# A change to a kernel

A Trainium2 kernel in raw Bass. Each change is traced through the code before it is run; then its result is given, and at the end why.

## The inputs

From the reference program:

~~~python
D_MODEL = 1024
BATCH = 1
SEQ = 256
DEPTH = 1
GDN_HEADS = 4
GDN_HEAD_DIM = 128
MLSTM_HEADS = 4
MLSTM_HEAD_DIM = 128
GDN_W = GDN_HEADS * GDN_HEAD_DIM
MLSTM_W = MLSTM_HEADS * MLSTM_HEAD_DIM
CONV_WIDTH = 4
GDN_CHUNK = 64
MLSTM_CHUNK = 64
PROJ_SIZES = (3 * GDN_W, GDN_W, GDN_HEADS, GDN_HEADS,
              2 * MLSTM_W, MLSTM_W, MLSTM_W, MLSTM_HEADS, MLSTM_HEADS)
PROJ_DIM = sum(PROJ_SIZES)
MEM_TOKENS = 256
XA_HEADS = 4
XA_HEAD_DIM = D_MODEL // XA_HEADS
PEER_HEADS = 8
PEER_N_KEYS = 128
PEER_N_EXPERTS = PEER_N_KEYS * PEER_N_KEYS
PEER_TOPK = 16
PEER_HALF = 128
PEER_QUERY_DIM = 2 * PEER_HALF
PEER_BLOCK = 128
NORM_EPS = 1e-6
DEPTH_2 = 2
N_A_LAYERS = DEPTH_2 // 2
N_B_LAYERS = DEPTH_2 - N_A_LAYERS
DN_ALPHA = (2.0 * DEPTH_2) ** 0.25
DN_BETA = (8.0 * DEPTH_2) ** -0.25
LN_EPS = 1e-5
FFN_DIM = int(math.ceil(8 * D_MODEL / 3 / 256)) * 256
SGU_HIDDEN = 4 * D_MODEL
SGU_HALF = SGU_HIDDEN // 2
SGU_GROUPS = 8
SGU_GROUP_DIM = SGU_HALF // SGU_GROUPS
def setup_inputs(seed=0):
    out = dict(first_inputs(seed))
    for name, value in second_inputs(seed + 1).items():
        if name != "x":
            out[name + "_2"] = value
    return out
def setup_inputs(seed=0):
    import zlib
    import numpy as np
    out = dict(_drawn_inputs(seed))
    spreads = {}
    factors = {'norm_mix_w': 5.847,
     'gdn_norm_w': 8.0,
     'mlstm_i_bias': 23.307,
     'mlstm_norm_w': 54.413,
     'norm_xa_w': 8.0,
     'norm_mem_w': 8.0,
     'norm_ffn_w': 64.0,
     'norm_final_w': 24.575,
     'rel_table_2': 3.962,
     'sgu_ln_g_2': 8.0,
     'sgu_ln_b_2': 51.489,
     'sgu_b_s_2': 4.709,
     'cmp_b1_2': 24.497}
    for name, (base, spread) in spreads.items():
        noise = np.random.default_rng([zlib.crc32(name.encode()), seed]).standard_normal(out[name].shape)
        drawn = base * np.exp(spread * noise) if base else spread * noise
        out[name] = jnp.asarray(drawn.astype(out[name].dtype))
    for name, factor in factors.items():
        out[name] = (out[name] * factor).astype(out[name].dtype)
    return out
~~~

## The kernel

This version passes the check below. Parts that the changes do not touch are left out, as marked.

~~~python
from contextlib import ExitStack, contextmanager
import numpy as np
import concourse.bass as bass
from concourse import mybir
F32 = mybir.dt.float32
U32 = mybir.dt.uint32
F32R = mybir.dt.float32r
ALU = mybir.AluOpType
ACT = mybir.ActivationFunctionType
AX_X = mybir.AxisListType.X
P = 128
D = 1024
SEQ = 256
TILES = SEQ // P
DC = D // P
COLS = 256
SLOT = DC * COLS
RING = 3
BUFFERS = 3
# ... lines 20 to 23 left out
HD = 128
CHUNK = 64
NCHUNK = SEQ // CHUNK
GW = HEADS * HD
# ... lines 28 to 30 left out
KEYS = 128
# ... lines 32 to 81 left out
class Signals:
    def __init__(self, nc, ctx, size):
        self.pools = [[ctx.enter_context(nc.semaphore(f"stage_{'even' if n == 0 else 'odd'}_{m}"))
                       for m in range(size)] for n in range(2)]
        self.stage = 0
        self.taken = 0
    def new(self):
        self.taken += 1
        return self.pools[self.stage % 2][self.taken - 1]
    def next_stage(self):
        self.stage += 1
        self.taken = 0
# ... lines 94 to 97 left out
class Weights:
    def __init__(self, ring, loaded, used):
        self.ring, self.loaded, self.used = ring, loaded, used
        self.segments = []
        self.count = 0
        self.issued = 0
        self.taken = 0
        self.hold = 1 << 30
# ... lines 106 to 113 left out
    def slot(self, g):
        return self.ring[:, g % RING, :]
# ... lines 116 to 128 left out
    def issue(self, sp, end):
        end = min(end, self.count)
        while self.issued < end:
            g = self.issued
            start, units, sources = [s for s in self.segments if s[0] <= g][-1]
            per = len(sources)
            body = RING // per
            u, k = divmod(g - start, per)
            last = min(start + units * per, end)
            turns = (last - g) // RING
            if k == 0 and per == RING and turns >= 3 and g >= RING:
                with sp.Fori(0, turns) as i:
                    for b in range(body):
                        for kk in range(per):
                            at = g + b * per + kk
                            self._one(sp, at, sources[kk], u + b + body * i, at // RING + i)
                self.issued += turns * RING
            else:
                self._one(sp, g, sources[k], u, g // RING)
                self.issued += 1
class Split:
    def __init__(self, k, ctx, name, shape):
        self.hi = k.sb(ctx, name + "_hi", shape, F32R)
        self.lo = k.sb(ctx, name + "_lo", shape, F32R)
    def at(self, *index):
        return self.hi[index], self.lo[index]
class Splitter:
    def __init__(self, k, ctx, g0, buffers=BUFFERS):
        self.k, self.g0, self.buffers = k, g0, buffers
        self.parts = k.split_parts
        if self.parts is None:
            self.parts = k.sb(ctx, "split_slots", [P, buffers, 2, SLOT], F32R)
        self.begun = 1 if k.begun == g0 else 0
        self.before = k.before
        self.high_done = k.sig.new()
        self.eaten = k.sig.new()
    def buffer(self, n):
        return (self.g0 + n) % self.buffers
    def high(self, act, n, i=0, per=0):
# ... lines 168 to 170 left out
        act.wait_ge(self.k.w.loaded[g % RING], 16 * (g // RING + per // RING * i + 1))
        if n >= self.buffers:
            act.wait_ge(self.eaten, n - self.buffers + 1 + per * i)
        elif self.before:
            act.wait_ge(*self.before.splits_eaten)
        for half in range(2):
            p = slice(half * SLOT // 2, (half + 1) * SLOT // 2)
            act.activation(self.parts[:, b, 0, p], self.k.w.slot(g)[:, p], ACT.Copy).then_inc(self.high_done, 1)
    def low(self, dve, n, i=0, per=0):
        if n < self.begun:
            return
        g, b = self.g0 + n, self.buffer(n)
        for half in range(2):
            p = slice(half * SLOT // 2, (half + 1) * SLOT // 2)
            dve.wait_ge(self.high_done, 2 * (n - self.begun) + half + 1 + 2 * per * i)
            ins = dve.tensor_tensor(self.parts[:, b, 1, p], self.k.w.slot(g)[:, p], self.parts[:, b, 0, p].bitcast(F32),
                                    ALU.subtract)
        ins.then_inc(self.k.w.used[g % RING], 1)
    def ready(self, pe, n, i=0, per=0):
        g = self.g0 + n
        pe.wait_ge(self.k.w.used[g % RING], g // RING + per // RING * i + 1)
    def panel(self, n):
        return [self.parts[:, self.buffer(n), q, :].rearrange("p (c n) -> p c n", c=DC) for q in range(2)]
    def rows(self, n):
        return [self.parts[:, self.buffer(n), q, :].rearrange("p (r n) -> p r n", r=2) for q in range(2)]
# ... lines 196 to 203 stand in the diff
    def highs(self, act):
        for half in range(2):
            self.high(act, half)
    def lows(self, dve):
        for half in range(2):
# ... lines 209 to 221 stand in the diff
    def __init__(self, splits_eaten, highed=None, written=None, banks_read=(), parts=None, turn=None):
        self.splits_eaten, self.highed, self.written, self.banks_read = splits_eaten, highed, written, banks_read
        self.parts, self.turn = parts, turn
        self.waited = 0
    def rows_high(self, pe):
        for signal, value in self.banks_read:
            pe.wait_ge(signal, value)
        if self.highed:
            pe.wait_ge(*self.highed)
    def rows_low(self, pe):
        if self.written:
            pe.wait_ge(*self.written)
    def part(self, pe, m, i):
        if m == 0 and i == 0:
            for signal, value in self.banks_read:
                pe.wait_ge(signal, value)
        value = self.parts(m, i)
        if value > self.waited:
            self.waited = value
            pe.wait_ge(self.written[0], value)
def high_first(pe, before, out, operands, x_on_right):
    started = []
    def banks():
# ... lines 245 to 288 left out
def passes(pe, out, left, right, start, stop):
    (lh, ll), (rh, rl) = left, right
    pe.matmul(out, lh, rh, start=start, stop=False)
    pe.matmul(out, lh, rl, start=False, stop=False)
    return pe.matmul(out, ll, rh, start=False, stop=stop)
def split_high(act, dst, src, scale=1.0):
    return act.activation(dst, src, ACT.Copy, scale=scale)
def split_low(dve, dst, src, hi, scale=1.0):
    return dve.scalar_tensor_tensor(dst, src, scale, hi.bitcast(F32), ALU.mult, ALU.subtract)
class Program:
    def __init__(self, nc, ctx, a):
        self.nc, self.ctx, self.a = nc, ctx, a
        self.names = {}
        self.split_parts = None
        self.begun = None
        self.open = None
        self.before = None
        self.gains_free = None
        self.sig = Signals(nc, ctx, 68)
        ring = self.sb(ctx, "ring", [P, RING, SLOT])
        loaded = [ctx.enter_context(nc.semaphore(f"slot_loaded_{r}")) for r in range(RING)]
        used = [ctx.enter_context(nc.semaphore(f"slot_used_{r}")) for r in range(RING)]
        self.w = Weights(ring, loaded, used)
        self.x = self.sb(ctx, "x_natural", [P, TILES, D])
        self.xT = Split(self, ctx, "x_transposed", [P, DC, SEQ])
        self.ident = self.sb(ctx, "ident", [P, P])
# ... lines 315 to 320 stand in the diff
        self.bias_spread = ctx.enter_context(nc.semaphore("bias_spread"))
        self.table_landed = ctx.enter_context(nc.semaphore("bias_table_landed"))
        self.masks_landed = ctx.enter_context(nc.semaphore("masks_landed"))
        self.boot = ctx.enter_context(nc.semaphore("booted"))
        self.psum = ctx.enter_context(nc.psum_tensor("banks", [P, 8, 512], F32))
    def sb(self, ctx, name, shape, dt=F32):
        self.names[name] = self.names.get(name, 0) + 1
        if self.names[name] > 1:
# ... lines 329 to 337 stand in the diff
    def joined_stages(self):
        self.sig.next_stage()
        with self.nc.Block() as block:
            self.open, self.before = block, None
            @block.gpsimd
# ... lines 343 to 354 left out
    def stream(self, sp):
        self.w.issue(sp, min(self.w.taken + RING, self.w.hold))
# ... lines 357 to 362 left out
def use_slot(pe, k, g, turn=None):
    pe.wait_ge(k.w.loaded[g % RING], 16 * ((g // RING if turn is None else turn) + 1))
def used_slot(engine, k, g, turn=None):
    engine.wait_ge(k.w.used[g % RING], (g // RING if turn is None else turn) + 1)
def linker(engine, step):
    count = [0]
    def link(ins):
        count[0] += 1
        ins.then_inc(step, 1)
        engine.wait_ge(step, count[0])
    return link
# ... lines 374 to 377 left out
class Begun:
    def __init__(self, k):
        self.x_landed = [k.sig.new() for _ in range(TILES)]
        self.ident_landed, self.gain_landed, self.cols_landed, self.ones_landed, self.zeroed = (k.sig.new() for _ in range(5))
        self.high, self.written = (k.sig.new() for _ in range(2))
def begin_program(k, begun, gain, bias, padded):
# ... lines 384 to 386 left out
    def _(sp):
        for i in range(TILES):
            sp.dma_start(k.x[:, i, :], a["x"][0][i * P:(i + 1) * P, :]).then_inc(begun.x_landed[i], 16)
        sp.dma_start(gain, a["norm_mix_w"].partition_broadcast(P).rearrange("p a d -> p (a d)")).then_inc(begun.gain_landed, 16)
        k.w.issue(sp, RING)
        sp.dma_start(k.cols[:, :], a["parameter_columns"]).then_inc(begun.cols_landed, 16)
        sp.dma_start(k.ones[:, :], consts[:, C_ONES, :]).then_inc(begun.ones_landed, 16)
    @block.scalar
    def _(act):
        act.dma_start(k.ident[:, :], consts[:, C_IDENT, :]).then_inc(begun.ident_landed, 16)
    @block.vector
    def _(dve):
        dve.memset(k.eps[:, 0:1], EPS).then_inc(k.boot, 1)
        dve.memset(k.eps[:, 1:2], LN_EPS).then_inc(k.boot, 1)
        dve.memset(padded[:, :, 0:3], 0.0).then_inc(begun.zeroed, 1)
        dve.memset(bias.table[32:33, :], NEG).then_inc(begun.zeroed, 1)
COL_MIX, COL_XA, COL_MEM, COL_FFN, COL_CONV, COL_B1 = 0, 8, 16, 24, 32, 112
def turn_chunks(pe, k, src, tile, ready, first=0, normed=None, own=range(8)):
    for c in own:
        if normed is not None and c % 4 == 0:
            pe.wait_ge(normed, 2 * tile + c // 4 + 1)
        ins = pe.transpose(k.psum[:, first + 2 * tile + c // 4, c % 4 * P:(c % 4 + 1) * P], src[:, c * P:(c + 1) * P],
# ... lines 409 to 417 stand in the diff
    warm = k.sb(ctx, "unused_root", [P, 1])
    squared, rooted, recip, normed, banks = (k.sig.new() for _ in range(5))
    highs, lows = split_turned(k, 4, k.xT, banks, begun.high, begun.written)
    begin = Beginning(k)
    @block.scalar
    def _(act):
        act.wait_ge(k.boot, 2)
        act.activation(warm[:, :], k.eps[:, 0:1], ACT.Sqrt)
        for i in range(TILES):
            act.wait_ge(begun.x_landed[i], 16)
            act.activation(xn[:, i, :], k.x[:, i, :], ACT.Square, accum_out=stat[:, 0, i:i + 1]).then_inc(squared, 1)
            act.wait_ge(squared, i + 1)
            act.activation(stat[:, 1, i:i + 1], stat[:, 0, i:i + 1], ACT.Sqrt, bias=k.eps[:, 0:1], scale=1.0 / D
                           ).then_inc(rooted, 1)
        highs(act, 0, 2)
        begin.highs(act)
        highs(act, 2, 4)
    @block.vector
    def _(dve):
        for i in range(TILES):
            dve.wait_ge(rooted, i + 1)
            dve.reciprocal(stat[:, 2, i:i + 1], stat[:, 1, i:i + 1]).then_inc(recip, 1)
            if i == 0:
                dve.wait_ge(begun.gain_landed, 16)
            dve.wait_ge(recip, i + 1)
            for n in range(2):
                own = slice(n * D // 2, (n + 1) * D // 2)
                dve.scalar_tensor_tensor(xn[:, i, own], k.x[:, i, own], stat[:, 2, i:i + 1], gain[:, own],
                                         ALU.mult, ALU.mult).then_inc(normed, 1)
# ... lines 447 to 458 left out
def split_turned(k, first, dst, banks, high, written):
    def highs(act, at=0, end=4):
        for b in range(at, end):
            act.wait_ge(banks, b + 1)
            split_high(act, dst.hi[bank_part(b)], bank4(k, first + b)).then_inc(high, 1)
    def lows(dve, at=0, end=4):
        for b in range(at, end):
            dve.wait_ge(high, b + 1)
            split_low(dve, dst.lo[bank_part(b)], bank4(k, first + b), dst.hi[bank_part(b)]).then_inc(written, 1)
    return highs, lows
def split_banks(k, first, dst, banks, high, written):
    def highs(act):
        for b in range(4):
            act.wait_ge(banks, b + 1)
            split_high(act, dst.hi[:, 2 * b:2 * b + 2, :], bank2(k, first + b)).then_inc(high, 1)
    def lows(dve):
        for b in range(4):
            dve.wait_ge(high, b + 1)
            split_low(dve, dst.lo[:, 2 * b:2 * b + 2, :], bank2(k, first + b), dst.hi[:, 2 * b:2 * b + 2, :]
                      ).then_inc(written, 1)
# ... lines 479 to 481 left out
def panels(k, items, small=None, along=None):
# ... lines 483 to 485 left out
    with ExitStack() as ctx, k.stage() as block:
# ... lines 487 to 534 left out
        def _(act):
# ... lines 536 to 545 left out
            for m in range(len(items)):
                if m + BUFFERS < len(items):
                    split.high(act, m + BUFFERS)
                if m in by_act:
                    func, scale = items[m][3], items[m][4]
# ... lines 551 to 622 left out
        own = slice(i * P, (i + 1) * P)
        for half in range(2):
# ... lines 625 to 632 left out
        added = k.sig.new()
# ... lines 634 to 661 left out
        sq = k.sb(ctx, "qk_squares", [P, 8, SEQ])
# ... lines 663 to 672 left out
        tapped, shaped, squared, sums, rooted, inverted, normed, scaled, gates_landed, expd, logs, cums, turned, copied, gstep = \
# ... lines 674 to 932 left out
        diag, low, up, rowexp, A, Y, W, X = (mats(n) for n in
            ("gc_diagonal", "decay_low", "decay_up", "row_exp", "A", "AtW", "inv_T", "inv"))
# ... lines 935 to 937 left out
        vs, ps, acts, pools, picked, multiplied, squared, Ys, updated = (k.sig.new() for _ in range(9))
# ... lines 939 to 1107 left out
        S = [k.sb(ctx, f"gdn_state_{n}", [P, HEADS, HD]) for n in range(2)]
        C = [k.sb(ctx, f"mlstm_state_{n}", [P, HEADS, V1]) for n in range(2)]
        vnew = k.sb(ctx, "v_new", [P, HEADS, HD])
        gain = k.sb(ctx, "head_gains", [P, HD + GW])
        vs, ps, acts, pools, landed, gained, panel_done, panel_read = (k.sig.new() for _ in range(8))
# ... lines 1113 to 1116 left out
        read, squares, gates = (s.go, s.mh), (diag, work), (s.z, s.mo)
# ... lines 1118 to 1122 left out
        def quad(bank, p=slice(0, P)):
            return k.psum[p, bank, :].rearrange("p (h d) -> p h d", h=HEADS)
        def two(bank, p=slice(0, P)):
# ... lines 1126 to 1234 left out
            def low(f):
                split.low(dve, f)
# ... lines 1237 to 1442 left out
def mixer_output(k, s, dst, gains):
    with ExitStack() as ctx, k.stage() as block:
        banks, high, written = (k.sig.new() for _ in range(3))
        gains_landed = k.sig.new()
        highs, lows = split_turned(k, 4, dst, banks, high, written)
        begin = Beginning(k)
# ... lines 1449 to 1470 left out
        k.before = Before((written, 4), (high, 4), (written, 4), parts=lambda m, i: 2 * i + m // 2 + 1)
    return gains_landed, 32
class PositionBias:
    def __init__(self, k, ctx):
        self.table = k.sb(ctx, "relative_table", [33, NH])
        self.onehot = k.sb(ctx, "bucket_onehot", [33, DISTS])
        self.rows = k.sb(ctx, "bias_by_distance", [NH, DISTS])
class MixerState:
    def __init__(self, k, ctx):
        def sb(name, shape):
            return k.sb(ctx, name, shape)
# ... lines 1482 to 1513 left out
def attend_memory(k, qT, kT, v):
    DH = D // HEADS
    scale = DH ** -0.5
    with ExitStack() as ctx, k.stage() as block:
# ... lines 1518 to 1520 left out
        scored, maxed, negated, expd, recip, scaled, turned, copied, mixed, high, written = (k.sig.new() for _ in range(11))
        highs, lows = split_banks(k, 4, k.xT, mixed, high, written)
        begin, before = Beginning(k), k.before
# ... lines 1524 to 1527 left out
        def _(pe):
# ... lines 1529 to 1543 left out
            for h in range(HEADS):
                pe.wait_ge(copied, h + 1)
                for half in range(2):
                    for m in range(2):
                        lo = h * DH + half * P
# ... lines 1549 to 1552 left out
        def _(dve):
# ... lines 1554 to 1558 left out
            for h in range(HEADS):
                dve.wait_ge(expd, 2 * (h + 1))
                dve.reciprocal(c[:, 3, 2 * h:2 * h + 2], c[:, 2, 2 * h:2 * h + 2]).then_inc(recip, 1)
                dve.wait_ge(recip, h + 1)
# ... lines 1563 to 1567 left out
        def _(act):
            act.wait_ge(*before.splits_eaten)
            begin.highs(act)
            for e in range(PAIRS):
                h, i = e // 2, e % 2
                act.wait_ge(negated, h + 1)
                act.activation(prob[:, e, :], k.psum[:, h, i * SEQ:(i + 1) * SEQ], ACT.Exp, bias=c[:, 1, e:e + 1],
                               scale=scale, accum_out=c[:, 2, e:e + 1]).then_inc(expd, 1)
            for h in range(HEADS):
                act.wait_ge(turned, h + 1)
                act.activation(probT[:, h, :, :], bank2(k, 4 + h), ACT.Copy).then_inc(copied, 1)
            highs(act)
        k.idle_pool(block)
        k.before = Before((written, 4), (high, 4), (written, 4), parts=lambda m, i: m + 1)
# ... lines 1582 to 1584 left out
def peer(k):
    with ExitStack() as ctx:
        room = ExpertRoom(k, ctx)
        k.split_parts = room.splits
        k.w.hold = k.w.taken + PEER_HEADS
        pick_and_run_experts(k, room)
        k.split_parts = None
    k.w.hold = 1 << 30
class ExpertRoom:
    def __init__(self, k, ctx):
        with ExitStack() as early:
# ... lines 1596 to 1601 stand in the diff
    def __init__(self, k, ctx):
        def sb(name, *shape, dt=F32):
            return k.sb(ctx, name, [P, *shape], dt)
        self.qT = sb("peer_q_T", HALVES, SEQ)
        self.keysT = sb("sub_keys_T", HALVES, KEYS)
        self.score = sb("key_scores", PEER_HEADS, 4, KEYS)
        self.rest = sb("scores_without_top", 4, KEYS)
        self.top = sb("top_scores", PEER_HEADS, 4, TOPK)
        self.topi = sb("top_keys_int", PEER_HEADS, 4, TOPK, dt=U32)
        self.topf = sb("top_keys", PEER_HEADS, 4, TOPK)
        self.cand = sb("candidates", TILES, TOPK, TOPK)
        self.crest = sb("candidates_without_top", TILES, TOPK * TOPK)
        self.best = sb("best", TILES, PEER_HEADS, TOPK)
        self.pos = sb("best_position", PEER_HEADS, TILES, TOPK, dt=U32)
        self.ab = sb("position_parts_int", TILES, 2, TOPK, dt=U32)
        self.abf = sb("position_parts", TILES, 2, TOPK)
        self.hit = [sb(f"position_hits_{b}", 4, TOPK, TOPK) for b in range(2)]
        self.picked = sb("picked_row_and_column", 4, PICKS)
        self.gate = sb("picked_gates", TILES, PICKS)
        self.col = sb("gate_sums", 2, TILES * PEER_HEADS)
class ExpertTiles:
    def __init__(self, k, ctx, g0):
        self.k, self.g0 = k, g0
        self.tables = [k.a["peer_u"], k.a["peer_v"][0].rearrange("(i j) d -> j i d", j=KEYS)]
        self.sixths = k.w.ring[:, :, :].rearrange("p r (f n) -> p (r f) n", f=2)
        self.hi = k.sb(ctx, "expert_hi", [P, 2, D], F32R)
        self.lo = k.sb(ctx, "expert_lo", [P, 2, D], F32R)
        self.high_done, self.low_done, self.eaten = (k.sig.new() for _ in range(3))
        self.first = 2 * ((g0 + PEER_HEADS) % RING)
# ... lines 1631 to 1634 left out
    def halves(self, n, half):
        own = slice(half * D // 2, (half + 1) * D // 2)
        return self.hi[:, n % 2, own], self.lo[:, n % 2, own]
# ... lines 1638 to 1645 left out
    def high(self, act, n, half):
        if half == 0:
            act.wait_ge(self.k.expert_landed[n % 6], 16 * (n // 6 + 1))
        if n >= 2:
            act.wait_ge(self.eaten, 2 * (n - 2) + half + 1)
        split_high(act, self.halves(n, half)[0], self.landing(n, half)).then_inc(self.high_done, 1)
    def low(self, dve, n, half):
        dve.wait_ge(self.high_done, 2 * n + half + 1)
        hi, lo = self.halves(n, half)
        split_low(dve, lo, self.landing(n, half), hi).then_inc(self.low_done, 1)
DEPTH = 47
FILL_FROM = 2
SLOT_LOWS = {(0, 1): 4, (1, 0): 5, (1, 7): 6, (1, 14): 7}
# ... lines 1659 to 1661 left out
LAST_SCATTER = KEYS - 4
# ... lines 1663 to 1667 left out
def pick_and_run_experts(k, room):
    g0 = k.w.take(PEER_HEADS)
    with ExitStack() as ctx, k.stage() as block:
        split = Splitter(k, ctx, g0)
        r = room.picks
        tiles = ExpertTiles(k, ctx, g0)
        acts = room.acts
        numbers = k.sb(ctx, "key_numbers", [P, KEYS])
        picksT = k.sb(ctx, "picks_T", [P, 3, SEQ])
        gelu = k.sb(ctx, "gelu", [P, 2, SEQ])
        with ExitStack() as early:
# ... lines 1679 to 1684 stand in the diff
        @block.sync
        def _(sp):
            sp.dma_start(numbers[:, :], k.a["constants"][:, C_IOTA * P:(C_IOTA + 1) * P]).then_inc(numbered, 16)
            sp.dma_start(r.keysT[:, :, :], k.a["peer_sub_keys"].rearrange("d (m n) -> d m n", n=KEYS)).then_inc(landed, 16)
# ... lines 1689 to 1694 stand in the diff
        def _(pe):
            def panel(m):
                if m >= 4:
                    pe.wait_ge(q_copied, m - 3)
                split.ready(pe, m)
                wh, wl = split.panel(m)
                for j in range(2):
                    own = slice(j * P, (j + 1) * P)
                    for c in range(DC):
                        ins = passes(pe, k.psum[:, m % 4, j * SEQ:(j + 1) * SEQ], (wh[:, c, own], wl[:, c, own]),
                                     k.xT.at(slice(0, P), c), c == 0, c == DC - 1)
                ins.then_inc(split.eaten, 1)
# ... lines 1707 to 1716 left out
            def u_products(m):
                if m >= 2:
                    pe.wait_ge(gelus, m - 1)
                for half in range(2):
                    pe.wait_ge(tiles.low_done, 2 * m + half + 1)
                    hi, lo = (part.rearrange("p (c n) -> p c n", c=DC // 2) for part in tiles.halves(m, half))
# ... lines 1723 to 1726 left out
                    ins.then_inc(tiles.eaten, 1)
            def turn_picks():
                pe.wait_ge(reduced, PEER_HEADS)
                for i in range(TILES):
                    for s in range(2):
                        at = (2 * s + i) * P
                        ins = pe.transpose(k.psum[:, 4, at:at + P], r.picked[:, 2 * i + s, :], k.ident[:, :])
                ins.then_inc(turned, 1)
                pe.wait_ge(vs, 5)
                for i in range(TILES):
                    ins = pe.transpose(k.psum[:, 5, i * P:(i + 1) * P], r.gate[:, i, :], k.ident[:, :])
                ins.then_inc(turned, 1)
            def scatter(g):
                pe.wait_ge(onehots, (GROUP + 1) * (g + 1))
                if g >= 4:
                    pe.wait_ge(multiplied, g - 3)
                for q in range(GROUP):
# ... lines 1744 to 1749 stand in the diff
                    pe.wait_ge(multiplied, GROUPS)
# ... lines 1751 to 1761 stand in the diff
            pe.wait_ge(landed, 16)
            for h in range(PEER_HEADS):
                scores(h)
                if h + 2 < PEER_HEADS:
                    panel(h + 2)
            for m in range(KEYS):
                u_products(m)
                if m == DEPTH + 1:
# ... lines 1770 to 1777 stand in the diff
                split.finished(act, m)
                act.activation(r.qT[:, 2 * m:2 * m + 2, :], bank2(k, m % 4), ACT.Copy).then_inc(q_copied, 1)
            def scores(h):
                act.wait_ge(scored, h + 1)
                act.activation(r.score[:, h, :, :], k.psum[:, 4 + h % 2, :].rearrange("p (a n) -> p a n", a=4),
                               ACT.Copy).then_inc(score_copied, 1)
            def activate(m):
                act.wait_ge(tiles.eaten, 2 * m + 2)
# ... lines 1786 to 1790 left out
                if seen < SEQ:
                    ins = act.activation(acts[:, m, seen:], product(m)[:, seen:], ACT.Gelu)
                ins.then_inc(gelus, 1)
            def place(g, done):
                act.wait_ge(made, g + 1)
                src = k.psum[:, g % 4, :].rearrange("p (q m) -> p m q", q=GROUP)
                act.activation(acts[:, done:, GROUP * g:GROUP * (g + 1)], src[:, done:, :], ACT.Copy).then_inc(placed, 1)
            def weights_high(m):
                if m >= 4:
                    act.wait_ge(tiles.eaten, 2 * KEYS + 2 * (m - 4) + 2)
                split_high(act, weighted[:, m % 4, 0, :], acts[:, m, :]).then_inc(w_high, 1)
# ... lines 1802 to 1813 left out
            for m in range(KEYS):
                tiles.high(act, m + 2, 0)
                activate(m)
                tiles.high(act, m + 2, 1)
                if m == DEPTH - 2:
                    act.wait_ge(vs, 2)
                    act.activation(r.gate[:, :, :].rearrange("p i n -> p (i n)"),
                                   r.best[:, :, :, :].rearrange("p i h n -> p (i h n)"), ACT.Exp).then_inc(expd, 1)
                if m == DEPTH + 1:
                    act.wait_ge(turned, 1)
                    act.activation(picksT[:, 0:2, :], bank2(k, 4), ACT.Copy).then_inc(copied, 1)
# ... lines 1825 to 1827 left out
            act.wait_ge(gated, KEYS - 1 - FIRST_SCATTER)
            for m in range(2):
                weights_high(m)
            for m in range(KEYS):
                if m + 2 < KEYS:
# ... lines 1833 to 1838 stand in the diff
            for h in range(PEER_HEADS):
                pool.wait_ge(hits, h + 1)
                part = r.hit[h % 2][:, :, :, :]
                pool.tensor_tensor(part, part, r.topf[:, h, :, :].unsqueeze(2).broadcast_to([P, 4, TOPK, TOPK]),
                                   ALU.mult).then_inc(chosen, 1)
        @block.vector
        def _(dve):
            done = [0]
            lows = [0]
            def fill(upto):
                if lows[0] < upto:
                    tiles.low(dve, lows[0] // 2, lows[0] % 2)
                    lows[0] += 1
# ... lines 1852 to 1926 left out
            for h in range(PEER_HEADS):
                most = 0 if h < FILL_FROM else 4 + per_head * (h - FILL_FROM)
                pauses = [0]
                def between():
                    slot = SLOT_LOWS.get((h, pauses[0]))
# ... lines 1932 to 1959 left out
            for m in range(FIRST_SCATTER, KEYS):
# ... lines 1961 to 1968 left out
                    multiply(g, m + 1)
            for m in range(2):
                weights_low(m)
            for m in range(KEYS):
                if m + 2 < KEYS:
# ... lines 1974 to 2022 stand in the diff
    sp.dma_start(gains[:, 1, :], k.a["ln_b_2"][layer, n].partition_broadcast(P)).then_inc(landed, 16)
class PostNorm:
    def __init__(self, k, ctx, split, gains, which, slots, final=False, squares=None, last=False):
        self.last = last
        self.k, self.split, self.gains, self.which, self.slots = k, split, gains, which, slots
        self.sq = k.sb(ctx, "centred_squares", [P, TILES, D]) if squares is None else squares
        self.stat = k.sb(ctx, "norm_stats", [P, 6, TILES])
        (self.gains_landed, self.tile_done, self.summed, self.negated, self.squared, self.rooted, self.recip, self.gained,
         self.normed, self.banks, self.highed, self.written) = (k.sig.new() for _ in range(12))
        self.begin = None if final else Beginning(k)
        self.gains_free = k.gains_free
        self.free = slots - BUFFERS
        self.halves = [slice(n * D // 2, (n + 1) * D // 2) for n in range(2)]
# ... lines 2036 to 2039 left out
    def store(self, sp):
        k = self.k
        sp.wait_ge(self.gains_landed, 32)
        if not self.begin:
            for i in range(TILES):
                sp.wait_ge(self.normed, 2 * i + 2)
                sp.dma_start(k.a["out"][0][i * P:(i + 1) * P, :], k.x[:, i, :]).then_inc(k.stored, 16)
            sp.wait_ge(k.stored, 16 * TILES)
    def low(self, dve, b):
        dst = self.k.xT
        dve.wait_ge(self.highed, b + 1)
        split_low(dve, dst.lo[bank_part(b)], bank4(self.k, 4 + b), dst.hi[bank_part(b)]).then_inc(self.written, 1)
    def high(self, act, b):
        act.wait_ge(self.banks, b + 1)
        split_high(act, self.k.xT.hi[bank_part(b)], bank4(self.k, 4 + b)).then_inc(self.highed, 1)
    def vector(self, dve):
        k, gains, stat = self.k, self.gains, self.stat
# ... lines 2057 to 2059 left out
        for i in range(TILES):
            x = k.x[:, i, :]
            dve.wait_ge(self.tile_done, i + 1)
            dve.scalar_tensor_tensor(x, x, DN_ALPHA, accumulated(k, i), ALU.mult, ALU.add,
                                     accum_out=stat[:, 0, i:i + 1]).then_inc(self.summed, 1)
# ... lines 2065 to 2079 left out
    def scalar(self, act):
        k, stat = self.k, self.stat
# ... lines 2082 to 2085 left out
        for i in range(TILES):
# ... lines 2087 to 2090 left out
            act.activation(self.sq[:, i, :], k.x[:, i, :], ACT.Square, bias=stat[:, 1, i:i + 1],
                           accum_out=stat[:, 2, i:i + 1]).then_inc(self.squared, 1)
            act.wait_ge(self.squared, i + 1)
            act.activation(stat[:, 3, i:i + 1], stat[:, 2, i:i + 1], ACT.Sqrt, bias=k.eps[:, 1:2],
                           scale=1.0 / D).then_inc(self.rooted, 1)
# ... lines 2096 to 2098 left out
    def ends(self):
        self.k.before = Before((self.tile_done, TILES), (self.highed, 4), (self.written, 4), ((self.written, 1),),
                               turn=self.turn_last)
        self.k.gains_free = self.normed
    def turn_last(self, pe, chunks):
        turn_chunks(pe, self.k, self.k.x[:, 1, :], 1, self.banks, 4, self.normed, chunks)
# ... lines 2105 to 2116 left out
    own = slice(i * P, (i + 1) * P)
    for half in range(2):
        cols = slice(half * 512, (half + 1) * 512)
        ins = passes(pe, k.psum[:, 2 * i + half, :], (aT[0][:, own], aT[1][:, own]), (w[0][:, cols], w[1][:, cols]),
                     start, stop)
# ... lines 2122 to 2165 left out
class RmsNorm:
    def __init__(self, k, ctx, split, gain, gain_landed, slots, begin):
        self.k, self.split, self.gain, self.gain_landed = k, split, gain, gain_landed
        self.xn = k.sb(ctx, "normed_rows", [P, TILES, D])
        self.stat = k.sb(ctx, "row_stats", [P, 3, TILES])
        self.warm = k.sb(ctx, "unused_root", [P, 1])
        (self.tile_done, self.added, self.squared, self.rooted, self.recip, self.normed, self.banks, self.highed,
         self.written) = (k.sig.new() for _ in range(9))
        self.begin = Beginning(k) if begin else None
        self.free = slots - BUFFERS
    def low(self, dve, b):
        dst = self.k.xT
        dve.wait_ge(self.highed, b + 1)
        split_low(dve, dst.lo[bank_part(b)], bank4(self.k, 4 + b), dst.hi[bank_part(b)]).then_inc(self.written, 1)
# ... lines 2180 to 2182 left out
    def vector(self, dve):
        k, stat = self.k, self.stat
# ... lines 2185 to 2187 left out
        def scale(i):
# ... lines 2189 to 2205 left out
    def scalar(self, act):
        k, stat = self.k, self.stat
        def squares(i):
# ... lines 2209 to 2222 left out
    def turn_last(self, pe, chunks):
        turn_chunks(pe, self.k, self.xn[:, 1, :], 1, self.banks, 4, self.normed, chunks)
# ... lines 2225 to 2233 left out
    def ends(self):
        self.k.before = Before((self.tile_done, TILES), (self.highed, 4), (self.written, 4), ((self.written, 1),),
                               turn=self.turn_last)
# ... lines 2237 to 2288 left out
        silus, gated, highs, lows = (k.sig.new() for _ in range(4))
# ... lines 2290 to 2395 left out
            def low(u, i):
                dve.wait_ge(highs, u + 1 + TURN * i)
                split_low(dve, hidden.lo[:, u % 2, :, :], act_out[:, u % 2, :, :], hidden.hi[:, u % 2, :, :]).then_inc(lows, 1)
# ... lines 2399 to 2415 left out
GATED = SGU_HALF // COLS
# ... lines 2417 to 2431 left out
        parts = k.sb(ctx, "sgu_part_stats", [P, TILES, GATED, 6])
        stat = k.sb(ctx, "sgu_stats", [P, TILES, 4])
# ... lines 2434 to 2620 left out
    def __init__(self, k, ctx):
        self.k_sel = k.sb(ctx, "k_sel_T", [P, KVG, SEQ])
        self.k_win = k.sb(ctx, "k_win_T", [P, KVG, SEQ])
        self.v_sel = k.sb(ctx, "v_sel", [P, TILES, KVG * HDIM])
        self.v_win = k.sb(ctx, "v_win", [P, TILES, KVG * HDIM])
        self.k_cmp = k.sb(ctx, "k_cmp_T", [P, KVG, 16])
        self.v_cmp = k.sb(ctx, "v_cmp", [16, KVG, HDIM])
        self.bias = k.sb(ctx, "position_bias", [P, NH, BIAS_W])
class CompressEnd:
    def __init__(self, k, ctx, s):
        self.k, self.s = k, s
        self.sums = k.sb(ctx, "cmp_hidden_sums", [KVG * NCMP, 2, COLS])
        self.hid = k.sb(ctx, "cmp_hidden", [P, 2, 2, KVG * NCMP])
        self.w2 = k.sb(ctx, "cmp_w2", [P, 2, 2, HDIM])
        self.half = [slice(0, HDIM), slice(HDIM, P)]
# ... lines 2636 to 2685 left out
        landed, panel_read, paired, blocked, summed, copied = (k.sig.new() for _ in range(6))
        half = [slice(0, HDIM), slice(HDIM, P)]
# ... lines 2688 to 2772 left out
        k.before = Before((split.eaten, SLOTS_KV), banks_read=((panel_read, SLOTS_KV), (summed, 2), (copied, 16)))
# ... lines 2774 to 2779 left out
def query_and_attend(k, s, qT, gates):
# ... lines 2781 to 2783 left out
    with ExitStack() as ctx, k.stage() as block:
# ... lines 2785 to 2800 left out
        landed, scored, biased, negmax, expd, vs, weighed, turned, copied, outs, high, written = \
            (k.sig.new() for _ in range(12))
        begin = Beginning(k)
# ... lines 2804 to 2812 left out
        def queries(pe, m, halves=range(2)):
# ... lines 2814 to 2853 left out
        def turn(pe, h):
# ... lines 2855 to 3008 left out
        def _(act):
            def exps(q):
                b = q % 3
                for i, scored_of, done in ((1, second, 1), (0, first, 2)):
                    act.wait_ge(negmax, 3 * q + done)
                    for hh in range(2):
                        for branch in range(2):
                            act.activation(scored_of[b][:, hh, branch, :], scored_of[b][:, hh, branch, :], ACT.Exp,
                                           bias=c[b][:, 0, hh, i, branch + 1:branch + 2],
                                           accum_out=c[b][:, 1, hh, i, branch + 1:branch + 2])
                act.wait_ge(negmax, 3 * q + 3)
                for hh in range(2):
                    for i in range(TILES):
                        ins = act.activation(cs[b][:, hh, i, 0:NCMP], cs[b][:, hh, i, 0:NCMP], ACT.Exp,
                                             bias=c[b][:, 0, hh, i, 0:1])
                ins.then_inc(expd, 1)
            def copy(h):
# ... lines 3026 to 3031 left out
                act.activation(flat(pT_last[b][:, :, :]), k.psum[:, 5, 0:B], ACT.Copy).then_inc(copied, 1)
                act.activation(cT[b][0:NCMP, :], k.psum[0:NCMP, 5, B:2 * B], ACT.Copy).then_inc(copied, 1)
            def output(j):
                act.wait_ge(outs, j + 1)
                split_high(act, k.xT.hi[:, j, :], k.psum[:, 6 + j % 2, 0:SEQ]).then_inc(high, 1)
            def queries_out(m):
                split.finished(act, m)
                act.activation(qT[:, 2 * m:2 * m + 2, :], bank2(k, 7), ACT.Copy, scale=HDIM ** -0.5).then_inc(odd_read, 1)
# ... lines 3040 to 3043 left out
            split_high(act, narrows.hi[:, :, :], narrow[:, :, :]).then_inc(narrow_high, 1)
# ... lines 3045 to 3047 left out
            for n in range(NH // 2 + 3):
# ... lines 3049 to 3053 left out
                if n == 0:
                    queries_out(1)
                    act.wait_ge(gates_turned, 1)
                    act.activation(gates[:, :, :], k.psum[:, 5, SEQ:SEQ + TILES * WIDTH].rearrange("p (i n) -> p i n", i=TILES),
                                   ACT.Copy).then_inc(narrow_read, 1)
                if n == 3:
                    queries_out(3)
                if n == NH // 2:
                    begin.highs(act)
                if n >= 3:
                    output(n - 3)
        k.idle_pool(block)
        k.before = Before((written, NH // 2), (high, NH // 2), (written, NH // 2), ((copied, 3 * NH),),
# ... lines 3067 to 3074 stand in the diff
            spatial_gating(k, gains)
        s = SharedKV(k, ctx)
        with ExitStack() as inner, k.joined_stages():
            end = CompressEnd(k, inner, s)
            swiglu(k, gains, 2)
            shared_kv(k, s, end)
# ... lines 3081 to 3130 left out
def mixer_and_memory(k):
    with ExitStack() as ctx:
        s = MixerState(k, ctx)
        with ExitStack() as core:
            bias = PositionBias(k, core)
            memT = Split(k, core, "memory_T", [P, DC, SEQ])
            with ExitStack() as inner:
# ... lines 3138 to 3140 left out
                gain, xn = rows[:, 0:D], rows[:, D:3 * D].rearrange("p (i d) -> p i d", i=TILES)
# ... lines 3142 to 3150 left out
        with ExitStack() as inner:
# ... lines 3152 to 3154 left out
            with k.joined_stages():
                landed = mixer_output(k, s, k.xT, gains)
# ... lines 3157 to 3198 left out
~~~

## The check

Each version is built for the chip and then run in the instruction-level simulator with its race detector on. The run must end, and the outputs must be finite and agree with the reference within bounds. A version can fail by a data race, a semaphore race, a deadlock, NaN or inf, wrong values, a read of memory that it has not written, or a refusal by the build. The simulator fills memory that was never written with NaN and refuses most reads of bytes that still belong to an earlier tile.

## Change 1, to the kernel above

~~~diff
--- before.py
+++ after.py
@@ -196,8 +196,8 @@
     def finished(self, engine, n, i=0, per=0):
         engine.wait_ge(self.eaten, n + 1 + per * i)
 class Beginning:
-    def __init__(self, k):
-        self.k, self.g = k, k.w.taken
+    def __init__(self, k, parts=None):
+        self.k, self.g, self.parts = k, k.w.taken, parts
         self.b = self.g % BUFFERS
         k.begun = self.g
         self.high_done = k.sig.new()
@@ -209,13 +209,15 @@
             self.low(dve, half)
     def high(self, act, half):
         k, p = self.k, slice(half * SLOT // 2, (half + 1) * SLOT // 2)
+        parts = k.split_parts if self.parts is None else self.parts
         act.wait_ge(k.w.loaded[self.g % RING], 16 * (self.g // RING + 1))
-        act.activation(k.split_parts[:, self.b, 0, p], k.w.slot(self.g)[:, p], ACT.Copy).then_inc(self.high_done, 1)
+        act.activation(parts[:, self.b, 0, p], k.w.slot(self.g)[:, p], ACT.Copy).then_inc(self.high_done, 1)
     def low(self, dve, half):
         k, p = self.k, slice(half * SLOT // 2, (half + 1) * SLOT // 2)
+        parts = k.split_parts if self.parts is None else self.parts
         dve.wait_ge(self.high_done, half + 1)
-        ins = dve.tensor_tensor(k.split_parts[:, self.b, 1, p], k.w.slot(self.g)[:, p],
-                                k.split_parts[:, self.b, 0, p].bitcast(F32), ALU.subtract)
+        ins = dve.tensor_tensor(parts[:, self.b, 1, p], k.w.slot(self.g)[:, p], parts[:, self.b, 0, p].bitcast(F32),
+                                ALU.subtract)
         if half == 1:
             ins.then_inc(k.w.used[self.g % RING], 1)
 class Before:
@@ -315,6 +317,7 @@
         self.ones = self.sb(ctx, "ones", [P, P])
         self.cols = self.sb(ctx, "parameter_columns", [P, NCOLS])
         self.eps = self.sb(ctx, "epsilons", [P, 2])
+        self.final_stat = self.sb(ctx, "final_stats", [P, 4, TILES])
         self.stored = ctx.enter_context(nc.semaphore("output_stored"))
         self.expert_landed = [ctx.enter_context(nc.semaphore(f"expert_rows_landed_{n}")) for n in range(6)]
         self.bias_stored = ctx.enter_context(nc.semaphore("bias_rows_stored"))
@@ -329,9 +332,11 @@
             name = f"{name}_{self.names[name]}"
         return ctx.enter_context(self.nc.sbuf_tensor(name, shape, dt))
     @contextmanager
-    def lasting_splits(self):
+    def lasting_splits(self, written=None):
         with ExitStack() as ctx:
             self.split_parts = self.sb(ctx, "split_slots", [P, BUFFERS, 2, SLOT], F32R)
+            if written is not None:
+                self.split_parts = written
             yield
             self.split_parts = None
     @contextmanager
@@ -409,9 +414,9 @@
                            k.ident[:, :])
         if c % 4 == 3:
             ins.then_inc(ready, 1)
-def stand_in(pe, k, n):
+def stand_in(pe, k, n, bank=1):
     for _ in range(n):
-        pe.matmul(k.psum[:, 1, 0:P], k.ident[:, :], k.ones[:, :], start=True, stop=True)
+        pe.matmul(k.psum[:, bank, 0:P], k.ident[:, :], k.ones[:, :], start=True, stop=True)
 def first_norm(k, ctx, begun, xn, gain):
     block = k.open
     stat = k.sb(ctx, "row_stats", [P, 3, TILES])
@@ -1596,6 +1601,11 @@
             self.splits = k.sb(early, "split_slots", [P, BUFFERS, 2, SLOT], F32R)
             k.sb(early, "first_blocks", [P, PICKS_AT * SEQ - 2 * BUFFERS * SLOT])
             self.picks = PickRoom(k, early)
+        with ExitStack() as late:
+            self.next_splits = k.sb(late, "split_slots", [P, BUFFERS, 2, SLOT], F32R)
+            k.sb(late, "norm_gain_bias", [P, 2, D])
+            self.final_gain = k.sb(late, "final_gain", [P, D])
+        k.next_splits, k.next_gain = self.next_splits, self.final_gain
         self.acts = k.sb(ctx, "expert_weights", [P, KEYS, SEQ])
 PICKS_AT = 60
 class PickRoom:
@@ -1679,6 +1689,8 @@
             rows, cols = (k.sb(early, name, [P, 2, GROUP, P]) for name in ("row_onehot", "column_onehot"))
         weighted = k.sb(ctx, "weighted_split", [P, 4, 2, SEQ], F32R)
         assert PICKS_AT > FIRST_SCATTER + 2
+        begin = Beginning(k, room.next_splits)
+        gain_landed, squared = (k.sig.new() for _ in range(2))
         (landed, numbered, q_copied, scored, score_copied, found, hits, chosen, reduced, vs, expd, turned, copied,
          gelus, gated, onehots, made, placed, multiplied, w_high, w_low, v_done, added) = (k.sig.new() for _ in range(23))
         STEPS = 35
@@ -1689,6 +1701,13 @@
             k.stream(sp)
             for n in range(2 * KEYS):
                 tiles.load(sp, n)
+            sp.wait_ge(w_low, KEYS)
+            sp.dma_start(room.final_gain[:, :], k.a["norm_final_w"].partition_broadcast(P)).then_inc(gain_landed, 16)
+            sp.wait_ge(tiles.low_done, 2 * (2 * KEYS - 2))
+            k.w.issue(sp, begin.g + 1)
+            sp.wait_ge(tiles.low_done, 2 * 2 * KEYS)
+            k.w.issue(sp, begin.g + RING)
+            sp.wait_ge(gain_landed, 16)
         def product(m):
             return k.psum[:, 6 + m % 2, 0:SEQ]
         @block.tensor
@@ -1744,6 +1763,11 @@
                     ins = pe.matmul(k.psum[:, g % 4, q * P:(q + 1) * P], rows[:, g % 2, q, :], cols[:, g % 2, q, :],
                                     start=True, stop=True)
                 ins.then_inc(made, 1)
+            def v_tile(m, half, i):
+                hi, lo = tiles.halves(KEYS + m, half)
+                own = slice(i * P, (i + 1) * P)
+                return passes(pe, k.psum[:, 2 * i + half, :], (weighted[:, m % 4, 0, own], weighted[:, m % 4, 1, own]),
+                              (hi, lo), m == 0, m == KEYS - 1)
             def v_products(m):
                 n = KEYS + m
                 if m == 0:
@@ -1751,11 +1775,8 @@
                 pe.wait_ge(w_low, m + 1)
                 for half in range(2):
                     pe.wait_ge(tiles.low_done, 2 * n + half + 1)
-                    hi, lo = tiles.halves(n, half)
                     for i in range(TILES):
-                        own = slice(i * P, (i + 1) * P)
-                        ins = passes(pe, k.psum[:, 2 * i + half, :], (weighted[:, m % 4, 0, own], weighted[:, m % 4, 1, own]),
-                                     (hi, lo), m == 0, m == KEYS - 1)
+                        ins = v_tile(m, half, i)
                     ins.then_inc(tiles.eaten, 1)
             panel(0)
             panel(1)
@@ -1770,8 +1791,16 @@
                     turn_picks()
                 for g in scattered_after(m):
                     scatter(g)
-            for m in range(KEYS):
+            for m in range(KEYS - 2):
                 v_products(m)
+            for i in range(TILES):
+                for m in (KEYS - 2, KEYS - 1):
+                    pe.wait_ge(w_low, m + 1)
+                    for half in range(2):
+                        pe.wait_ge(tiles.low_done, 2 * (KEYS + m) + half + 1)
+                        ins = v_tile(m, half, i)
+                ins.then_inc(v_done, 1)
+            stand_in(pe, k, 10, 7)
         @block.scalar
         def _(act):
             def queries(m):
@@ -1833,6 +1862,15 @@
                     weights_high(m + 2)
                     for half in range(2):
                         tiles.high(act, KEYS + m + 2, half)
+                if m == KEYS // 2:
+                    act.activation(k.final_stat[:, 3, 0:1], k.eps[:, 0:1], ACT.Sqrt)
+            act.wait_ge(w_low, KEYS)
+            begin.highs(act)
+            act.wait_ge(added, 1)
+            act.activation(acts[:, 0:D // SEQ, :].rearrange("p m n -> p (m n)"), k.x[:, 0, :], ACT.Square,
+                           accum_out=k.final_stat[:, 0, 0:1]).then_inc(squared, 1)
+            act.wait_ge(squared, 1)
+            act.activation(k.final_stat[:, 1, 0:1], k.final_stat[:, 0, 0:1], ACT.Sqrt, bias=k.eps[:, 0:1], scale=1.0 / D)
         @block.gpsimd
         def _(pool):
             k.sig.clear_other(pool)
@@ -1974,49 +2012,51 @@
                     weights_low(m + 2)
                     for half in range(2):
                         tiles.low(dve, KEYS + m + 2, half)
-            dve.wait_ge(tiles.eaten, 4 * KEYS)
             for t in range(TILES):
+                begin.low(dve, t)
+                dve.wait_ge(v_done, t + 1)
                 dve.tensor_tensor(k.x[:, t, :], accumulated(k, t), k.x[:, t, :], ALU.add).then_inc(added, 1)
 def final_norm(k):
     with ExitStack() as ctx, k.stage() as block:
-        gain = k.sb(ctx, "final_gain", [P, D])
-        sq = k.sb(ctx, "final_squares", [P, TILES, D])
-        stat = k.sb(ctx, "final_stats", [P, 3, TILES])
+        k.sb(ctx, "final_gain_place", [P, D])
+        gain = k.next_gain
+        sq = k.sb(ctx, "final_squares", [P, D])
+        stat = k.final_stat
         banks, high, written, normed = (k.sig.new() for _ in range(4))
         highs, lows = split_turned(k, 4, k.xT, banks, high, written)
-        begin = Beginning(k)
-        landed, squares, rooted, vs = (k.sig.new() for _ in range(4))
+        squared, rooted, recip = (k.sig.new() for _ in range(3))
         @block.sync
         def _(sp):
-            sp.dma_start(gain[:, :], k.a["norm_final_w"].partition_broadcast(P)).then_inc(landed, 16)
             k.stream(sp)
+        def turn_last(pe, chunks):
+            turn_chunks(pe, k, k.x[:, 1, :], 1, banks, 4, normed, chunks)
         @block.tensor
         def _(pe):
-            for i in range(TILES):
-                turn_chunks(pe, k, k.x[:, i, :], i, banks, 4, normed)
+            stand_in(pe, k, 6)
+            turn_chunks(pe, k, k.x[:, 0, :], 0, banks, 4, normed)
+            stand_in(pe, k, 4)
+            pe.wait_ge(rooted, 1)
+            stand_in(pe, k, 4)
         @block.scalar
         def _(act):
-            for i in range(TILES):
-                act.activation(sq[:, i, :], k.x[:, i, :], ACT.Square, accum_out=stat[:, 0, i:i + 1]).then_inc(squares, 1)
-            act.wait_ge(squares, TILES)
-            act.activation(stat[:, 1, :], stat[:, 0, :], ACT.Sqrt, bias=k.eps[:, 0:1], scale=1.0 / D).then_inc(rooted, 1)
-            begin.highs(act)
+            act.activation(sq[:, :], k.x[:, 1, :], ACT.Square, accum_out=stat[:, 0, 1:2]).then_inc(squared, 1)
+            act.wait_ge(squared, 1)
+            act.activation(stat[:, 1, 1:2], stat[:, 0, 1:2], ACT.Sqrt, bias=k.eps[:, 0:1], scale=1.0 / D).then_inc(rooted, 1)
             highs(act)
         @block.vector
         def _(dve):
-            link = linker(dve, vs)
-            dve.wait_ge(rooted, 1)
-            link(dve.reciprocal(stat[:, 2, :], stat[:, 1, :]))
-            dve.wait_ge(landed, 16)
             for i in range(TILES):
+                if i == 1:
+                    dve.wait_ge(rooted, 1)
+                dve.reciprocal(stat[:, 2, i:i + 1], stat[:, 1, i:i + 1]).then_inc(recip, 1)
+                dve.wait_ge(recip, i + 1)
                 for n in range(2):
                     part = k.x[:, i, n * D // 2:(n + 1) * D // 2]
                     dve.scalar_tensor_tensor(part, part, stat[:, 2, i:i + 1], gain[:, n * D // 2:(n + 1) * D // 2],
                                              ALU.mult, ALU.mult).then_inc(normed, 1)
-            begin.lows(dve)
             lows(dve)
         k.idle_pool(block)
-        k.before = Before((written, 4), (high, 4), (written, 4), ((written, 1),))
+        k.before = Before((high, 4), (high, 4), (written, 4), turn=turn_last)
 def load_gains(k, sp, gains, landed, which):
     layer, n = divmod(which, 3)
     sp.dma_start(gains[:, 0, :], k.a["ln_g_2"][layer, n].partition_broadcast(P)).then_inc(landed, 16)
@@ -3067,8 +3107,8 @@
                           parts=lambda m, i: 2 * m + 2)
 def second_block(k):
     with ExitStack() as ctx:
+        ctx.enter_context(k.lasting_splits(k.next_splits))
         gains = k.sb(ctx, "norm_gain_bias", [P, 2, D])
-        ctx.enter_context(k.lasting_splits())
         with k.joined_stages():
             final_norm(k)
             swiglu(k, gains, 0)
~~~

### Trace

1. Hunks in diff order.
- `Beginning` takes an optional `parts`, used in `high`/`low` instead of `k.split_parts`.
- `final_stat` [P,4,TILES] becomes permanent.
- `lasting_splits(written)` reserves a place but hands out an older handle.
- `stand_in` gets a bank argument.
- `ExpertRoom` lays out `next_splits`, gains and `final_gain`, frees them, then lays `acts` over them.
- The expert stage gets `begin`, `gain_landed` and `squared`, and SP waits and loads.
- PE regroups the last two v products by tile, with `v_done` and stand-ins in bank 7.
- ACT adds a warm Sqrt, `begin.highs`, and Square and Sqrt of tile 0.
- DVE swaps the `eaten` wait for `begin.low` and `v_done`.
- `final_norm` loses its own gain, Beginning and first-tile statistics. Its `Before` becomes `Before((high, 4), (high, 4), (written, 4), turn=turn_last)`.
- `second_block` reserves splits before gains.

2. Overlay sizes. `next_splits` is 3·2·2048·4 = 49152 bytes, the gains 8192 and `final_gain` 4096, so 61440 in all. One row m of `acts` is 1024 bytes. Splits therefore lie under rows 0 to 47 and `final_gain` under rows 56 to 59. Does anyone still read those rows when they are overwritten? The acts readers are `weights_high` and, in the low parts, DVE. SP and ACT both do `wait_ge(w_low, KEYS)`, the 128th low, which follows every high. DVE's own `begin.low` waits on `high_done`, which comes after that ACT wait. Closed.

3. Does the Square scratch hit the begun buffer? `acts[:, 0:D // SEQ, :]` is rows 0 to 3, bytes 0 to 4095: buffer 0, high part, first half. `begin.b` is g % 3. By the shapes, slots taken earlier are 16 for the projections (4096/256), 4 for the mixer output, 16 for the memory attention and 8 for the queries, so g = 44 and b = 2, bytes 32768 to 49151. The take calls for the earlier slots are left out, but on these counts there is no overlap.

4. Ring reuse. Slot 44 is r = 2, and `tiles.first` = 2·(44 % 3) = 4, so tiles with n % 6 in {0,1} land there. The last are 252 and 253. `low_done >= 2*(254)` = 508 means tiles 0 to 253 have had their lows done, each after its high. Tiles 254 and 255 lie in the next slot, and the second wait is 512 before issuing 45 and 46. `stream` had stopped at `hold` = 44, so the first new issue is 44. ACT waits for `loaded[2] >= 16*15`. Ordered.

5. Can the tail lock? `v_products` now gives `eaten` up to 2·254 = 508. The last consumer is `tiles.high(255, 1)`: 2·253+1+1 = 508. `weights_high(127)` needs 256+2·123+2 = 504. The dropped increments have no printed waiter left, since DVE's wait for 512 is gone. SP reaches its new waits after all 256 loads; the lows they need depend neither on `begin` nor on the gain. No cycle.

6. PSUM at the tail. For i = 0, m = 126 and 127 write banks 0 and 1, then `v_done` = 1. DVE reads 0 and 1 while PE goes on with 2 and 3. `start` stays at m = 0 and `stop` falls on 127. The TensorE page of the Trainium skill says matmuls complete in program order, so one increment on the last covers both banks. Bank 7 last held product 127; its gelu precedes ACT's weights, which reach PE through `w_low`. Stand-ins there are separate from DVE's banks.

7. Statistics. ACT's Square of tile 0 waits `added >= 1`; its Sqrt waits `squared`. The reciprocal of tile 0 runs in the next block, after `Block` has ended. For tile 1, DVE waits `rooted` before scaling x, after Square has read it. `final_gain` is waited for by SP (`gain_landed`, 16) before its program ends, and `final_gain_place` holds the same offset behind splits and gains. `Splitter` skips slot 44 because `k.begun == g0` still holds.

8. Hand-over inside the joined block. `final_norm` and `swiglu` share one Block, so no barrier stands between them; `Before` carries the ordering. `splits_eaten` = (high,4) guards memory already free since step 2, so that weakening is harmless. `banks_read`, however, falls to its default `()`. It was `((written, 1),)`, and both `PostNorm.ends` and `RmsNorm.ends` pass it together with `turn`. What did it protect? `turn_chunks` fills banks 4 to 7, and `split_low` of b = 0 reads `bank4(k, 4)` on DVE, then increments `written` to 1.

9. Is that read ordered otherwise? `rows_high` loops over `banks_read` (empty) and then waits `highed` = (high,4). `high` counts only ACT copies: `split_high(...).then_inc(high, 1)`. DVE's `lows(dve)` starts only after both halves of tile 1 are normed. PE's `turn_last` needs just those `normed` counts, so transposes and highs run beside the lows. High reaching 4 says nothing about `written`; the wait for (written,4) is in `rows_low`, which gates the later low passes, after the high ones have already written their output.

10. Which bank does the first product of `swiglu` write? Its PE lines and the rest of `high_first` are left out. `accumulated(k, i)` needs banks 0 to 3 for the down products, so gate and up results belong in 4 to 7, and the old wait for exactly one low, that of bank 4, points to bank 4 first. PE would then write bank 4 while DVE may still be reading it. The PSUM page of the Trainium skill makes a TensorE write and a VectorE read of one bank and quadrant at once an error, and here no semaphore orders the two.

11. Remaining places. `stand_in` in bank 1 at the start of `final_norm` follows the previous block. DVE's scaling of x tile 1 waits on `rooted`. `turn_last` keeps `normed` counts 3 and 4. No fault there.

12. Weighing. The overlay, ring and tail counts all hold. The one missing edge is bank 4, from DVE's first low to PE's first high product. The race detector would see it however the timing falls, before any wrong value. The forecast is a data race; the doubt lies in the unprinted bank choice of `swiglu`.

Verdict before the run: it fails with a data race (chance of passing: 30 in 100).

### Result

The version failed with a data race.

~~~text
PsumBankConflict: PSUM bank conflict (core 0): PE WRITE(banks) and the earlier DVE READ(banks) both use PSUM bank 4, partitions 0-31, and nothing orders them: the earlier instruction is DVE instruction #1790 and engine PE is only synchronized with DVE instructions through #1788.
Prior Instruction I-15290 : DVE TensorScalarPtr wait:S[stage_odd_1]>=1 out=[dt.float32r@x_transposed_lo_set:[[2048, 128], [256, 4], [1, 128]]] in=[dt.float32@banks_set+2048:[[4096, 128], [1, 512]], 1, dt.float32@x_transposed_hi_set:[[2048, 128], [256, 4], [1, 128]]] op0=AluOpType.mult reverse0=False op1=AluOpType.subtract reverse1=False apply_transpose=False is_tensor_scalar_addr=False is_scalar_tensor_tensor=True is_tensor_tensor_scan=False negate_second_output=False  update:S[stage_odd_2]++1
Current Instruction I-15352 :  PE Matmult wait:S[stage_odd_1]>=3 out=[dt.float32@banks_set+2048:[[4096, 128], [1, 256]]] in=[dt.float32r@x_transposed_hi_set:[[2048, 128], [1, 256]], dt.float32r@split_slots_5_set+8192:[[12288, 128], [1, 128]]] start_tensor_calc=True stop_tensor_calc=False tile_size=(128, 128) tile_position=(0, 0) 
~~~

## Trying a fix

Step 10 found it: DVE #1790, the low that raises `stage_odd_2` (`written`), reads bank 4, while PE I-15352 writes it after `stage_odd_1` (`high`) >= 3. PE knows DVE only through #1788. The repair restores `((written, 1),)` in `final_norm`; both `ends` already pass it.

~~~diff
--- before.py
+++ after.py
@@ -2057,5 +2057,5 @@
             lows(dve)
         k.idle_pool(block)
-        k.before = Before((high, 4), (high, 4), (written, 4), turn=turn_last)
+        k.before = Before((high, 4), (high, 4), (written, 4), ((written, 1),), turn=turn_last)
 def load_gains(k, sp, gains, landed, which):
     layer, n = divmod(which, 3)
~~~

The first product in bank 4 should now follow the low that reads it. That low needs `high` 1 and all four `normed` counts, none of which needs `turn_last`, so the added wait closes no cycle. Later banks likely rest on the `written` 4 wait, as after the other norms. The remaining risk is a second fault in left-out lines, such as `swiglu` tensors laid over `final_squares`. Chance of passing: 87 in 100.

The patched version passed the check.

The run confirms that a wait for the first low is what `final_norm` lacked, and that no second fault shows in the simulator; the patched version was not run on a chip. It cures the fault: the wait holds the first bank 4 product, and what PE has behind it, until that low is done, and the rest of the change stays. The forecast's reliance of later banks on `written` 4 is a guess at left-out lines. The printed hand-overs show no further place to mend.

## Why change 1 failed

The rule is that of the Trainium skill's PSUM page: engines must be ordered per bank and quadrant, whichever columns they touch. Before the change, `((written, 1),)` gave that order in this joined block.

By that page a chip could go wrong too: a TensorE write that overlaps a VectorE read raises `PSUM_COLLISION`, and the read mostly gets wrong data. A write that lands before the read destroys the values still to be read.

The trace in hindsight. Steps 8 to 10 decided it: the dropped `banks_read`, `high` counting ACT copies only, and bank 4 as the first target.

Step 9 does not fit the failing product in "then waits `highed` = (high,4)": the message shows PE waiting for 3. The likely route is `high_first`, most of whose body is left out, with the product of the first chunk issued before `high` reaches 4. The conclusion stands either way, since no count of `high` orders DVE's read.

Step 10 inferred the bank from `accumulated` and the old wait, since the `swiglu` lines are left out; the message settles it as bank 4. Step 3 rested on left-out take calls; the operand `split_slots_5_set+8192` is buffer 2 (2·2·2048 = 8192), so b = 2 holds. The patched version's pass agrees with the closed steps on overlay, ring and tail in the simulator, though no run tested those hunks alone.

To carry over. When a hand-over such as `Before` is rewritten between stages joined in one block, check each dropped argument for the engine whose PSUM read it covered; a count raised by ACT's high copies, which wait for no low, cannot stand for DVE's read of the same bank.
